# A change to a kernel

A Trainium2 kernel in Tile for eight cores. Each change is traced through the code before it is run; then its result is given, and at the end why.

## The inputs

From the reference program:

~~~python
D_MODEL = 2048
BATCH = 1
SEQ = 256
DEPTH = 1
GRID_W = 64
HEAD_DIM = 128
N_Q_HEADS = 16
N_KV_HEADS = 4
Q_BLOCK = 128
ROPE_THETA = 10000.0
ROPE_AXIS_DIM = HEAD_DIM // 2
HGRN_HEADS = D_MODEL // 128
HGRN_EXPAND = 128
HGRN_HEAD_V = D_MODEL // HGRN_HEADS
HGRN_CHUNK = 64
D_FF = 4 * D_MODEL
PLE_DIM = 256
EPS = 1e-6
ATTN_Q = N_Q_HEADS * HEAD_DIM
ATTN_KV = N_KV_HEADS * HEAD_DIM
HGRN_K = HGRN_HEADS * HGRN_EXPAND
HGRN_V = HGRN_HEADS * HGRN_HEAD_V
IN_SPLITS = (ATTN_Q, ATTN_KV, ATTN_KV, HGRN_K, HGRN_K, HGRN_K, HGRN_V, HGRN_V, D_MODEL, D_MODEL)
D_IN = ATTN_Q + 2 * ATTN_KV + 3 * HGRN_K + 2 * HGRN_V + 2 * D_MODEL
kernel_name = "hybrid_gqa_axialrope_hgrn2_bidir_gated_merge"
_drawn_inputs = setup_float32
def setup_float32(seed: int = 0) -> dict:
    key = jax.random.key(0)
    ks = jax.random.split(key, 20)
    f32 = jnp.float32
    nrm = lambda k, shape, scale: jax.random.normal(k, shape, f32) * scale
    gain = lambda k, shape: 1.0 + 0.05 * jax.random.normal(k, shape, f32)
    return {
        "x": jax.random.normal(ks[0], (BATCH, SEQ, D_MODEL), f32),
        "p": jax.random.normal(ks[1], (DEPTH, BATCH, SEQ, PLE_DIM), f32),
        "g_mix": gain(ks[2], (DEPTH, D_MODEL)),
        "w_in": nrm(ks[3], (DEPTH, D_MODEL, D_IN), D_MODEL ** -0.5),
        "g_q": gain(ks[4], (DEPTH, HEAD_DIM)),
        "g_k": gain(ks[5], (DEPTH, HEAD_DIM)),
        "w_o_attn": nrm(ks[6], (DEPTH, ATTN_Q, D_MODEL), ATTN_Q ** -0.5),
        "hgrn_lb": nrm(ks[7], (DEPTH + 1, 2, HGRN_K), 0.5),
        "g_hgrn": gain(ks[8], (DEPTH, HGRN_HEAD_V)),
        "w_o_hgrn": nrm(ks[9], (DEPTH, HGRN_V, D_MODEL), HGRN_V ** -0.5),
        "w_out": nrm(ks[10], (DEPTH, D_MODEL, D_MODEL), D_MODEL ** -0.5),
        "g_mlp": gain(ks[11], (DEPTH, D_MODEL)),
        "w_up": nrm(ks[12], (DEPTH, D_MODEL, D_FF), D_MODEL ** -0.5),
        "w_down": nrm(ks[13], (DEPTH, D_FF, D_MODEL), D_FF ** -0.5),
        "g_ple": gain(ks[14], (DEPTH, D_MODEL)),
        "w_ple_gate": nrm(ks[15], (DEPTH, D_MODEL, D_MODEL), D_MODEL ** -0.5),
        "w_ple": nrm(ks[16], (DEPTH, PLE_DIM, D_MODEL), PLE_DIM ** -0.5),
        "g_final": gain(ks[17], (D_MODEL,)),
    }
def setup_float32(seed=0):
    import zlib
    import numpy as np
    out = dict(_drawn_inputs(seed))
    spreads = {}
    factors = {'g_q': 8.0, 'g_k': 8.0, 'hgrn_lb': 3.826, 'g_hgrn': 3.318, 'g_ple': 26.018}
    for name, (base, spread) in spreads.items():
        noise = np.random.default_rng([zlib.crc32(name.encode()), seed]).standard_normal(out[name].shape)
        drawn = base * np.exp(spread * noise) if base else spread * noise
        out[name] = __import__('jax').numpy.asarray(drawn.astype(out[name].dtype))
    for name, factor in factors.items():
        out[name] = (out[name] * factor).astype(out[name].dtype)
    return out
def setup_inputs():
    return {k: jnp.asarray(v).astype(jnp.bfloat16) for k, v in setup_float32(0).items()}
~~~

## The kernel

This version passes the check below. Parts that the changes do not touch are left out, as marked.

~~~python
import numpy as np
import concourse.bass as bass
from concourse import mybir
from concourse.masks import make_identity
BF = mybir.dt.bfloat16
F32 = mybir.dt.float32
AF = mybir.ActivationFunctionType
ALU = mybir.AluOpType
AX = mybir.AxisListType
S = 256
D = 2048
KT = D // 128
EPS = 1e-6
GRID_W = 64
THETA = 10000.0
GATE_FLOOR = -10.0
SIG_FLOOR = -40.0
OFF = dict(q=0, k=2048, v=2560, qr=3072, ff=5120, fb=7168, i=9216, g=11264, ga=13312, gr=15360)
def input_shard_spec():
    a = ("core_a", "core_b", "hbm")
    return {
        "w_o_attn": (None, None, a),
# ... lines 23 to 33 left out
def rope_consts():
    t = np.arange(S)
    inv = THETA ** (-np.arange(0, 64, 2, dtype=np.float32) / 64.0)
    ar = (t // GRID_W)[:, None].astype(np.float32) * inv[None, :]
    ac = (t % GRID_W)[:, None].astype(np.float32) * inv[None, :]
    c = np.concatenate([np.cos(ar), np.cos(ac)], axis=1)
    s = np.concatenate([np.sin(ar), np.sin(ac)], axis=1)
    cs = np.stack([c, s], axis=1).reshape(2, 128, 2, 64).transpose(1, 0, 2, 3)
    return np.ascontiguousarray(cs.astype(np.float32)).reshape(128, 256)
LEVELS = (64, 32, 16, 8)
def kernel(tc, ins, outs):
    nc = tc.nc
    out = outs[0]
    G = [list(range(8))]
    c_rope = nc.inline_tensor(rope_consts(), name="c_rope")
    c_par = nc.inline_tensor(np.repeat((np.arange(8) % 2).astype(np.float32)[:, None], 128, axis=1), name="c_par")
    with (
        tc.sbuf_pool(name="const", bufs=1) as cp,
        tc.sbuf_pool(name="wts", bufs=8) as wp,
        tc.sbuf_pool(name="rem", bufs=1) as rp,
        tc.sbuf_pool(name="loc", bufs=1) as lp,
        tc.psum_pool(name="mm", bufs=6) as pp,
        tc.psum_pool(name="sm", bufs=2) as sp,
    ):
# ... lines 58 to 61 left out
        def mm_tile(name):
            return pp.tile([128, 512], F32, name=name, tag="mm")
        def sm_tile(name, shape=(128, 512), dt=F32):
            return sp.tile(list(shape), dt, name=name, tag="sm")
        E = mybir.EngineType
        ALL = {E.PE, E.Activation, E.DVE, E.Pool, E.SP}
        def tt(eng, o, a, b, op):
            eng.tensor_tensor(o, a, b, op)
        oa_all = rp.tile([128, 8, 512], BF, name="oa_all")
        oh_all = rp.tile([128, 8, 512], BF, name="oh_all")
        mx_all = [rp.tile([128, 8, 256], BF, name=f"mx_all{b}") for b in range(2)]
        x1_all = [rp.tile([128, 8, 256], BF, name=f"x1_all{b}") for b in range(2)]
        kv_all = mx_all[0]
        x2_all = x1_all
        fin_all = [rp.tile([128, 8, 256], BF, name=f"fin_all{b}") for b in range(2)]
        fs_all = [rp.tile([128, 8, 2], F32, name=f"fs_all{b}") for b in range(2)]
        u_all = [
            [t[:, :, 256 * b:256 * b + 256] for t in (oa_all, oh_all) for b in range(2)],
            [t[:] for t in mx_all + fin_all],
        ]
        ss_all = rp.tile([8, 256], F32, name="ss_all")
        ss_all2 = [rp.tile([8, 128], F32, name=f"ss_allb{b}") for b in range(2)]
        shared = [oa_all, oh_all] + mx_all + x1_all + fin_all + fs_all + [ss_all] + ss_all2
        win = ins["w_in"][0].rearrange("(k p) n -> p k n", p=128)
        with (
            tc.collective(replica_groups=G, shared_outs=[t[:] for t in shared], sems=25) as cc,
            tc.manual_schedule(engines=ALL),
        ):
            sem_i = [0]
            groups_ = {}
            def bcast(dst, src, pattern="R p f -> S p R f", key=None, last=True):
                if key not in groups_:
                    groups_[key] = (cc.sems[sem_i[0]], [], [])
                    sem_i[0] += 1
                sem, incs, dsts = groups_[key]
                incs.append(cc.remote_dma_broadcast_einops(dst, src, remote_sem=sem, repeat=pattern))
                dsts.append(dst)
                if last:
                    cc.wait_inc(sem, sum(incs), acquire=dsts)
                    del groups_[key]
            hT = wp.tile([128, KT, S], BF, name="hT", tag="w")
            nc.vector.memset(hT[:, 0, 0:1], 0.0)
            nc.scalar.preload_act_table_set("natural_log_exp_and_others")
            ident = cp.tile([128, 128], BF, name="ident")
            make_identity(nc, ident[:])
            x_sb = [lp.tile([128, D], BF, name=f"x{i}", tag="t4k", bufs=5) for i in range(2)]
# ... lines 108 to 110 left out
            xown = cp.tile([128, 2, 256], BF, name="xown")
            for i in range(2):
                nc.gpsimd.tensor_copy(xown[:, i], x_sb[i][:, bass.ds(xoff, 256)])
            mask = cp.tile([128, 6, 128], BF, name="mask")
            blk = lp.tile([128, 4, 128], BF, name="blk", tag="t1k", bufs=2)
            nc.gpsimd.memset(blk[:], 1.0)
            for n, b in enumerate(LEVELS):
                v = blk[:, n].rearrange("p (n b) -> p n b", b=b)
                nc.gpsimd.affine_select(out=v, in_=v, compare_op=ALU.is_ge, fill=0.0, base=0, pattern=[[-b, 128 // b], [0, b]], channel_multiplier=1)
                nc.gpsimd.affine_select(out=v, in_=v, compare_op=ALU.is_ge, fill=0.0, base=b - 1, pattern=[[b, 128 // b], [0, b]], channel_multiplier=-1)
            nc.gpsimd.tensor_scalar(mask[:, 0], blk[:, 0], -1.0, 1.0, ALU.mult, ALU.add)
            for n in range(1, 4):
                nc.gpsimd.tensor_tensor(mask[:, n], blk[:, n - 1], blk[:, n], ALU.subtract)
            for n, sg in ((4, 1), (5, -1)):
                nc.gpsimd.affine_select(out=mask[:, n], in_=blk[:, 3], compare_op=ALU.is_ge, fill=0.0, base=0, pattern=[[sg, 128]], channel_multiplier=-sg)
            graw = cp.tile([32, 128], BF, name="graw")
# ... lines 127 to 129 left out
            identf = cp.tile([128, 128], F32, name="identf")
            def after(d, trig):
                if trig is not None:
                    tc.add_manual_dep(
                        d.ins, trig.ins.name,
                        mybir.DependencyInfo(mybir.DependencyClass.Sync, mybir.DependencyReason.DATA), reason="load order",
                    )
            def w_cols(name, off, parts=1):
                w = wp.tile([128, KT, 256], BF, name=name, tag="w")
                n = KT // parts
                for c in range(parts):
                    nc.sync.dma_start(out=w[:, n * c:n * c + n, :], in_=win[:, n * c:n * c + n, bass.ds(pid * 256 + off, 256)])
                return w
            w_ff = w_cols("w_ff", OFF["ff"], 4)
            w_fb = w_cols("w_fb", OFF["fb"], 2)
            rope = lp.tile([128, 2, 2, 64], F32, name="rope", tag="t2k", bufs=6)
            nc.sync.dma_start(out=rope[:].rearrange("p a b c -> p (a b c)"), in_=c_rope[:, :])
            gqk = cp.tile([128, 2, 128], BF, name="gqk")
            nc.sync.dma_start(out=gqk[:, 0, :], in_=ins["g_q"][0].partition_broadcast(128))
            nc.sync.dma_start(out=gqk[:, 1, :], in_=ins["g_k"][0].partition_broadcast(128))
            par = cp.tile([128, 3], F32, name="par")
            nc.sync.dma_start(out=par[:, 0:1], in_=c_par[bass.ds(pid, 1), :].rearrange("o p -> p o"))
            w_qr = w_cols("w_qr", OFF["qr"], 2)
            w_kv = wp.tile([128, KT, 128], BF, name="w_kv", tag="w")
# ... lines 154 to 157 left out
            graw2 = cp.tile([32, 128], BF, name="graw2")
# ... lines 159 to 162 left out
            p_sb = cp.tile([128, 2, 256], BF, name="p_sb")
            nc.sync.dma_start(out=p_sb[:], in_=ins["p"][0, 0].rearrange("(i t) c -> t i c", t=128))
            wple = cp.tile([128, 2, 256], BF, name="wple")
            nc.sync.dma_start(out=wple[:], in_=ins["w_ple"][0].rearrange("(k p) n -> p k n", p=128))
            gfin = cp.tile([128, 256], BF, name="gfin")
            w_ga = wp.tile([128, KT, 256], BF, name="w_ga", tag="w")
            w_gr = wp.tile([128, KT, 256], BF, name="w_gr", tag="w")
            def load_gate(w, key, k0, k1, trig=None):
                after(nc.sync.dma_start(out=w[:, k0:k1], in_=win[:, k0:k1, bass.ds(pid * 256 + OFF[key], 256)]), trig)
            load_gate(w_ga, "ga", 0, 1)
            def w_part(name, key):
                w = wp.tile([128, KT, 256], BF, name=name, tag="w")
                v = ins[key][0].rearrange("(k p) n -> p k n", p=128)
                def load(h, trig):
                    after(nc.sync.dma_start(out=w[:, 8 * h:8 * h + 8], in_=v[:, 8 * h:8 * h + 8, :]), trig)
                return w, load
            def w_full(name, key, trig=None, parts=2):
                w = wp.tile([128, KT, 256], BF, name=name, tag="w")
                n = KT // parts
                v = ins[key][0].rearrange("(k p) n -> p k n", p=128)
                for c in range(parts):
                    after(nc.sync.dma_start(out=w[:, n * c:n * c + n, :], in_=v[:, n * c:n * c + n, :]), trig)
                return w
            w_up, w_dn = [], []
            def load_up_k(w, c, k0, k1, trig):
                after(nc.sync.dma_start(out=w[:, k0:k1], in_=ins["w_up"][0].rearrange("(k p) n -> p k n", p=128)[:, k0:k1, 256 * c:256 * c + 256]), trig)
            def load_up_half(w, c, h, trig):
                after(nc.sync.dma_start(out=w[:, 8 * h:8 * h + 8], in_=ins["w_up"][0].rearrange("(k p) n -> p k n", p=128)[:, 8 * h:8 * h + 8, 256 * c:256 * c + 256]), trig)
            def load_dn(c, trig=None):
                w = wp.tile([128, 2, 8, 256], BF, name=f"w_dn{c}", tag="w")
                v = ins["w_down"][0].rearrange("(r c h p) n -> p c h r n", r=8, c=4, h=2)
                for h in range(2):
                    after(nc.sync.dma_start(out=w[:, h], in_=v[:, c, h]), trig)
                w_dn.append(w)
            gT = cp.tile([128, 32], F32, name="gT")
            tps = []
            groups = ((0, 4), (4, 4), (8, 4), (12, 2), (14, 2))
            for k0, nk in groups:
                tp = pp.tile([128, 4, 256], BF, name="tp", tag="mm")
                tps.append(tp)
                for j in range(nk):
                    nc.tensor.transpose(tp[:, j, 0:128], x_sb[0][:, 128 * (k0 + j):128 * (k0 + j) + 128], ident[:])
            gps = sm_tile("gps", (128, 1024), BF)
            nc.tensor.transpose(gps[:, 0:32], graw[:], ident[0:32, 0:32])
            nc.vector.tensor_copy(gT[:], gps[:, 0:32])
            nc.vector.tensor_copy(identf[:], ident[:])
            onesc = cp.tile([128, 1], BF, name="onesc")
            nc.vector.memset(onesc[:], 1.0)
            ones8 = cp.tile([8, 128], F32, name="ones8")
            nc.vector.memset(ones8[:], 1.0)
            onesf = lp.tile([128, 128], F32, name="onesf", tag="sq", bufs=2)
            nc.vector.memset(onesf[:], 1.0)
            ones16 = cp.tile([128, 16], F32, name="ones16")
            nc.vector.memset(ones16[:], 1.0)
            mhalf = cp.tile([128, 1], F32, name="mhalf")
            nc.vector.memset(mhalf[:], -0.5)
            mean8 = cp.tile([8, 1], F32, name="mean8")
            nc.vector.memset(mean8[:], 1.0 / D)
            epsc = cp.tile([128, 1], F32, name="epsc")
            nc.vector.memset(epsc[:], EPS)
            C = lp.tile([128, 2, 2, S + 4], F32, name="C")
            nc.vector.memset(C[:, :, :, 0:1], 0.0)
            def rsqrt_mean(dst, ss, n):
                nc.scalar.activation(dst, ss, AF.Ln, scale=1.0 / n, bias=epsc[0:dst.shape[0], :])
                nc.scalar.activation(dst, dst, AF.Exp, scale=-0.5)
            st = cp.tile([128, 4, 2], F32, name="st")
            junk = lp.tile([128, D], BF, name="junk", tag="t4k", bufs=5)
            nc.scalar.activation(junk[:], x_sb[0][:], AF.Square, accum_out=st[:, 0, 0:1])
            for n, (k0, nk) in enumerate(groups):
                tp = tps[n]
                for j in range(nk):
                    nc.tensor.transpose(tp[:, j, 128:256], x_sb[1][:, 128 * (k0 + j):128 * (k0 + j) + 128], ident[:])
                for j in range(nk):
                    k = k0 + j
                    if n in (1, 4):
                        nc.scalar.activation(hT[:, k, :], tp[:, j, :], AF.Copy, scale=gT[:, k:k + 1])
                    else:
                        nc.vector.tensor_scalar(hT[:, k, :], tp[:, j, :], gT[:, k:k + 1], None, ALU.mult)
            junk = lp.tile([128, D], BF, name="junk", tag="t4k", bufs=5)
            nc.scalar.activation(junk[:, 0:1024], x_sb[1][:, 0:1024], AF.Square, accum_out=st[:, 0, 1:2])
            nc.vector.scalar_tensor_tensor(
                junk[:, 1024:2048], x_sb[1][:, 1024:2048], 1.0, x_sb[1][:, 1024:2048], ALU.mult, ALU.mult, accum_out=st[:, 3, 0:1],
            )
            nc.vector.tensor_tensor(st[:, 0, 1:2], st[:, 0, 1:2], st[:, 3, 0:1], ALU.add)
            rsqrt_mean(st[:, 1], st[:, 0], D)
            rs, rs2, lnrs = st[:, 1], st[:, 2], st[:, 3]
            nc.scalar.activation(lnrs, rs, AF.Ln)
            diag = lp.tile([128, 2, 128], F32, name="diag", tag="t1k", bufs=2)
# ... lines 251 to 254 left out
            lbw = cp.tile([128, 4, 4], F32, name="lbw")
# ... lines 256 to 259 left out
            nc.scalar.activation(ltmp, ltmp, AF.Ln, bias=1.0)
            nc.scalar.activation(lb, ltmp, AF.Exp, scale=-1.0)
            nc.vector.tensor_scalar(omlb, lb, -1.0, 1.0, ALU.mult, ALU.add)
            nc.vector.tensor_scalar(nomlb, lb, 1.0, None, ALU.subtract)
            def proj_T(ps, w, j):
                for k in range(KT):
                    nc.tensor.matmul(
                        ps[:, 256 * j:256 * j + 256], lhsT=w[:, k, 128 * j:128 * j + 128], rhs=hT[:, k, :],
                        start=(k == 0), stop=(k == KT - 1),
                    )
            def proj_t(ps, o_, w, i, ks=range(KT)):
                for k in ks:
                    nc.tensor.matmul(
                        ps[:, o_:o_ + 256], lhsT=hT[:, k, 128 * i:128 * i + 128], rhs=w[:, k, :],
                        start=(k == 0), stop=(k == KT - 1),
                    )
            def sig_chain(t):
                nc.scalar.activation(t, t, AF.Exp, scale=-1.0)
                nc.scalar.activation(t, t, AF.Ln, bias=1.0)
                nc.scalar.activation(t, t, AF.Exp, scale=-1.0)
            ropeg = cp.tile([128, 2, 2, 2, 128], F32, name="ropeg")
            gneg = cp.tile([128, 2, 128], BF, name="gneg")
            nc.gpsimd.tensor_scalar(gneg[:], gqk[:], -1.0, None, ALU.mult)
            def halves(ap):
                return ap.rearrange("p (a h c) -> p a h c", a=2, h=2)
# ... lines 285 to 291 left out
            rsB = cp.tile([128, S], F32, name="rsB")
            rsB2 = rsB[:].unsqueeze(1).to_broadcast([128, 2, S])
            ef = lp.tile([128, 2, 2, S], F32, name="ef", tag="t4k", bufs=5)
            l1 = lp.tile([128, 2, 2, S], F32, name="l1", tag="t4k", bufs=5)
            l2 = lp.tile([128, 2, 2, S], F32, name="l2", tag="t4k", bufs=5)
            kk = lp.tile([128, 2, 2, S], BF, name="kk")
            psf = [mm_tile("ps_f") for d in range(2)]
            proj_T(psf[0], w_ff, 0)
            proj_T(psf[0], w_ff, 1)
            pr_ = sm_tile("ps_rs")
            for i in range(2):
                nc.tensor.matmul(pr_[:, 128 * i:128 * i + 128], lhsT=onesf[:], rhs=diag[:, i], start=True, stop=True)
            proj_T(psf[1], w_fb, 0)
            proj_T(psf[1], w_fb, 1)
            ps_kv = [mm_tile(f"ps_kv{i}") for i in range(2)]
            nc.vector.tensor_copy(rsB[:], pr_[:, 0:S])
            qn = lp.tile([128, 2, 3, 128], F32, name="qn", tag="t3k", bufs=2)
            qb = lp.tile([128, 2, 3, 128], F32, name="qb", tag="t3k", bufs=2)
            qsq = lp.tile([128, 128], F32, name="qsq")
            qst = lp.tile([128, 2, 3, 2], F32, name="qst")
            qkn = lp.tile([128, 2, 2, 128], BF, name="qkn")
            ps_q = [mm_tile(f"ps_q{i}") for i in range(2)]
            kvb = lp.tile([128, 2, 128], BF, name="kvb")
            kvl = lp.tile([128, 2, 2, 128], BF, name="kvl")
            def rope_sq(i, n):
                ps, c0 = (ps_q[i], 128 * n) if n < 2 else (ps_kv[i], 0)
                nc.scalar.activation(qsq[:], ps[:, c0:c0 + 128], AF.Square, accum_out=qst[:, i, n, 0:1])
            def rope_rs(i, ns):
                sl = slice(ns[0], ns[-1] + 1)
                nc.scalar.activation(qst[:, i, sl, 1], qst[:, i, sl, 0], AF.Ln, scale=rs2[:, i:i + 1], bias=epsc[:])
                nc.scalar.activation(qst[:, i, sl, 1], qst[:, i, sl, 1], AF.Exp, scale=-0.5, bias=lnrs[:, i:i + 1])
            def rope_part(i, n):
                ps, c0 = (ps_q[i], 128 * n) if n < 2 else (ps_kv[i], 0)
                nc.vector.tensor_tensor(qn[:, i, n], ps[:, c0:c0 + 128], ropeg[:, i, n // 2, 0], ALU.mult)
                for hf in range(2):
                    o_ = qb[:, i, n].rearrange("p (a h c) -> p a h c", a=2, h=2)[:, :, hf]
                    x_ = ps[:, c0:c0 + 128].rearrange("p (a h c) -> p a h c", a=2, h=2)[:, :, 1 - hf]
                    s_ = ropeg[:, i, n // 2, 1].rearrange("p (a h c) -> p a h c", a=2, h=2)[:, :, hf]
                    nc.vector.tensor_tensor(o_, x_, s_, ALU.mult)
            def kv_part(i):
                rope_sq(i, 2)
                nc.scalar.activation(qst[:, i, 2, 1:2], qst[:, i, 2, 0:1], AF.Ln, scale=rs2[:, i:i + 1], bias=epsc[:])
                nc.scalar.activation(qst[:, i, 2, 1:2], qst[:, i, 2, 1:2], AF.Exp, scale=par[:, 2:3], bias=lnrs[:, i:i + 1])
                return nc.vector.tensor_scalar(kvb[:, i], qn[:, i, 2], qst[:, i, 2, 1:2], None, ALU.mult)
            def mask_kv():
                nc.vector.tensor_scalar(par[:, 1:2], par[:, 0:1], -1.0, 1.0, ALU.mult, ALU.add)
                nc.vector.tensor_scalar(par[:, 2:3], par[:, 1:2], -0.5, None, ALU.mult)
                nc.vector.tensor_scalar(ropeg[:, :, 1, 0], ropeg[:, :, 1, 0], par[:, 1:2], par[:, 0:1], ALU.mult, ALU.add)
                nc.vector.tensor_scalar(ropeg[:, :, 1, 1], ropeg[:, :, 1, 1], par[:, 1:2], None, ALU.mult)
            def scan(d):
                for h in range(2):
                    nc.vector.tensor_tensor_scan(C[:, d, h, 1:S + 1], l2[:, d, h], l1[:, d, h], 0.0, ALU.add, ALU.subtract)
            for d in range(2):
                nc.vector.tensor_tensor(ef[:, d], psf[d][:].rearrange("p (h t) -> p h t", h=2), rsB2, ALU.mult)
# ... lines 346 to 348 left out
                else:
                    scan(0)
                nc.scalar.activation(ef[:, d], ef[:, d], AF.Exp, scale=-1.0)
                nc.scalar.activation(l1[:, d], ef[:, d], AF.Ln, bias=1.0)
                for h in range(2):
                    nc.scalar.activation(l2[:, d, h], ef[:, d, h], AF.Ln, bias=1.0, scale=lb[:, 2 * d + h:2 * d + h + 1])
            qt, kt_, larg = {}, {}, {}
            def lev_args(eng, b, ds=(0, 1)):
                npair = S // (2 * b)
                if b not in larg:
                    larg[b] = lp.tile([128, 2, 2, S], F32, name="lev_a", tag="t4k", bufs=5)
                arg = larg[b]
                for d in ds:
                    for h in range(2):
                        def half(shift, f):
                            v = C[:, d, h, shift:shift + S].rearrange("p (n f b) -> p n f b", f=2, b=b)
                            return v[:, :, f]
                        ref = C[:, d, h, 0:S].rearrange("p (n f b) -> p n f b", f=2, b=b)[:, :, 1, 0:1].to_broadcast([128, npair, b])
                        def dst(qk, f):
                            return arg[:, qk, h].rearrange("p (n f b) -> p n f b", f=2, b=b)[:, :, f]
                        if d == 0:
                            tt(eng, dst(0, 1), half(1, 1), ref, ALU.subtract)
                            tt(eng, dst(1, 0), ref, half(1, 0), ALU.subtract)
                        else:
                            tt(eng, dst(0, 0), ref, half(0, 0), ALU.subtract)
                            tt(eng, dst(1, 1), half(0, 1), ref, ALU.subtract)
            def lev_exp(b):
                e = lp.tile([128, 2, 2, S], BF, name="lev_e", tag="t2k", bufs=6)
                nc.scalar.activation(e[:], larg[b][:], AF.Exp)
                return e
            def lev_mult(b, e, eng=nc.vector):
                qt[b] = lp.tile([128, 2, S], BF, name=f"qt{b}", tag="q1k", bufs=10)
                kt_[b] = lp.tile([128, 2, S], BF, name=f"kt{b}", tag="q1k", bufs=10)
                eng.tensor_tensor(qt[b][:], qq[:], e[:, 0], ALU.mult)
                for h in range(2):
                    for f in range(2):
                        v = lambda ap: ap.rearrange("p (n f b) -> p n f b", f=2, b=b)[:, :, f]
                        eng.tensor_tensor(v(kt_[b][:, h]), v(kk[:, f, h]), v(e[:, 1, h]), ALU.mult)
            def leaf_args(eng):
                lf = lp.tile([128, 2, 2, S], F32, name="lf", tag="t4k", bufs=5)
# ... lines 389 to 403 left out
            lev_args(nc.gpsimd, 64, (1,))
            nc.scalar.activation(ef[:], l1[:], AF.Exp, scale=-1.0)
            ps = mm_tile("ps_qr")
            proj_T(ps, w_qr, 0)
# ... lines 408 to 414 left out
            qx = lp.tile([128, 2, S], F32, name="qx", tag="t2k", bufs=6)
            qe = lp.tile([128, 2, S], F32, name="qe", tag="t2k", bufs=6)
# ... lines 417 to 419 left out
            for d in range(2):
                for h in range(2):
                    j = 2 * d + h
                    nc.vector.tensor_scalar(kk[:, d, h], ef[:, d, h], nomlb[:, j:j + 1], omlb[:, j:j + 1], ALU.mult, ALU.add)
            for i in range(2):
                rope_part(i, 2)
                nc.vector.tensor_tensor(qn[:, i, 2], qn[:, i, 2], qb[:, i, 2], ALU.add)
            for i in range(2):
                g_kv = kv_part(i)
            bcast(kv_all[:], kvb[:].rearrange("p i d -> p (i d)"))
            load_gate(w_ga, "ga", 1, 16, g_kv)
            load_gate(w_gr, "gr", 0, 16, g_kv)
# ... lines 432 to 435 left out
            for i in range(2):
# ... lines 437 to 442 left out
                if i == 0:
                    qq = lp.tile([128, 2, S], BF, name="qq")
                    nc.vector.tensor_tensor(qq[:], qx[:], qe[:], ALU.mult)
                    lep = lp.tile([128, 2, 2, S], BF, name="lev_e", tag="t2k", bufs=6)
                    nc.scalar.activation(lep[:], lf[:], AF.Exp)
                    lem = lp.tile([128, 2, 2, S], BF, name="lev_e", tag="t2k", bufs=6)
                    nc.scalar.activation(lem[:], lf[:], AF.Exp, scale=-1.0)
            lq = lp.tile([128, 2, 2, S], BF, name="lq", tag="t2k", bufs=6)
            lk = lp.tile([128, 2, 2, S], BF, name="lk", tag="t2k", bufs=6)
# ... lines 452 to 461 left out
            vv = lp.tile([128, 2, 256], BF, name="vv")
            gx = lp.tile([128, 2, 256], F32, name="gx")
            ge = lp.tile([128, 2, 256], F32, name="ge", tag="t4k", bufs=5)
# ... lines 465 to 469 left out
            qkT = lp.tile([128, 3, S], BF, name="qkT")
            tp = sm_tile("tpq", (128, 1024), BF)
            for n in range(3):
                for i in range(2):
# ... lines 474 to 478 left out
            for i in range(2):
                nc.scalar.activation(vv[:, i], ps_i[i][:, 0:256], AF.Copy, scale=rs[:, i:i + 1])
            lev_mult(32, e32, nc.gpsimd)
            proj_t(ps_g[1], 0, w_g, 1, range(0, 8))
# ... lines 483 to 485 left out
            pr = lp.tile([128, 2, 2, S], BF, name="pr", tag="t2k", bufs=6)
            mxs = lp.tile([128, 2, 2, 2], F32, name="mxs")
            for h in range(2):
                ps = mm_tile("ps_s")
                for i in range(2):
                    nc.tensor.matmul(ps[:, 256 * i:256 * i + 256], lhsT=qkT[:, h, 128 * i:128 * i + 128], rhs=qkT[:, 2, :], start=True, stop=True)
                nc.vector.tensor_reduce(mxs[:, h, 0], ps[:].rearrange("p (i k) -> p i k", i=2), axis=AX.X, op=ALU.max, negate=False)
                nc.vector.tensor_tensor(mxs[:, h, 0], mxs[:, h, 0], qst[:, :, h, 1], ALU.mult)
                for i in range(2):
                    nc.scalar.activation(
                        pr[:, h, i], ps[:, 256 * i:256 * i + 256], AF.Exp, bias=mxs[:, h, 0, i:i + 1], scale=qst[:, i, h, 0:1],
                        accum_out=mxs[:, h, 1, i:i + 1],
                    )
            proj_t(ps_g[1], 0, w_g, 1, range(8, 16))
            def gx_evac(i):
                nc.vector.tensor_scalar(gx[:, i], ps_g[i][:, 0:256], rs[:, i:i + 1], None, ALU.mult)
                nc.vector.tensor_scalar(ge[:, i], gx[:, i], SIG_FLOOR, None, ALU.max)
# ... lines 503 to 508 left out
            gT2 = cp.tile([128, 32], F32, name="gT2")
            gps = sm_tile("gps2", (128, 1024), BF)
            nc.tensor.transpose(gps[:, 0:32], graw2[:], ident[0:32, 0:32])
            nc.vector.tensor_copy(gT2[:], gps[:, 0:32])
            sig_chain(ge[:])
            nc.gpsimd.tensor_tensor(gx[:], gx[:], ge[:], ALU.mult)
            gs = lp.tile([128, 2, 2, S], F32, name="gs")
            def gate_evac(n, j, src):
                nc.vector.tensor_tensor(gs[:, n, j], src, rsB[:], ALU.mult)
                nc.vector.tensor_scalar(gs[:, n, j], gs[:, n, j], SIG_FLOOR, None, ALU.max)
            ps_ga = [mm_tile(f"ps_ga{j}") for j in range(2)]
            ps_gr = [mm_tile(f"ps_gr{j}") for j in range(2)]
            def proj_gate(ps, w, j, ks=range(KT)):
                for k in ks:
                    nc.tensor.matmul(ps[j][:, 0:256], lhsT=w[:, k, 128 * j:128 * j + 128], rhs=hT[:, k, :], start=(k == 0), stop=(k == KT - 1))
            proj_gate(ps_ga, w_ga, 0)
            cross = lp.tile([128, 2, 2, 128], BF, name="cross", tag="t1k", bufs=2)
            ps = mm_tile("ps_x")
            for h in range(2):
                for i in range(2):
                    nc.tensor.matmul(
                        ps[:, 256 * h + 128 * i:256 * h + 128 * i + 128],
                        lhsT=kt_[128][:, h, 128 * (1 - i):128 * (1 - i) + 128], rhs=qt[128][:, h, 128 * i:128 * i + 128],
                        start=True, stop=True,
                    )
            nc.scalar.activation(cross[:].rearrange("p h i t -> p (h i t)"), ps[:], AF.Copy)
            proj_gate(ps_ga, w_ga, 1, range(0, 8))
            lev_mult(8, e8)
            scm = [lp.tile([128, 2, 6, 128], BF, name=f"scm{i}", tag="t3k", bufs=2) for i in range(2)]
            def scores(i):
                sl = slice(128 * i, 128 * i + 128)
                for h in range(2):
                    ps = mm_tile("ps_l")
                    for n, b in enumerate(LEVELS):
                        nc.tensor.matmul(ps[:, 128 * n:128 * n + 128], lhsT=kt_[b][:, h, sl], rhs=qt[b][:, h, sl], start=True, stop=True)
                    nc.vector.tensor_tensor(scm[i][:, h, 0:4].rearrange("p n t -> p (n t)"), ps[:], mask[:, 0:4].rearrange("p n t -> p (n t)"), ALU.mult)
                ps = mm_tile("ps_lf")
                for h in range(2):
                    for d in range(2):
                        nc.tensor.matmul(ps[:, 256 * h + 128 * d:256 * h + 128 * d + 128], lhsT=lk[:, d, h, sl], rhs=lq[:, d, h, sl], start=True, stop=True)
                nc.vector.tensor_tensor(
                    scm[i][:, :, 4:6], ps[:].rearrange("p (h n t) -> p h n t", h=2, n=2),
                    mask[:, 4:6].unsqueeze(1).to_broadcast([128, 2, 2, 128]), ALU.mult,
                )
            prT = lp.tile([128, 2, 2, S], BF, name="prT")
            o_at = cp.tile([128, 2, S], BF, name="o_at")
            for h in range(2):
                tp = sm_tile("tpp", (128, 1024), BF)
                for kt in range(2):
                    for i in range(2):
# ... lines 559 to 567 left out
            w_oh = w_full("w_oh", "w_o_hgrn")
            bcast(oa_all[:], o_at[:].rearrange("p h t -> p (h t)"))
            w_ot = w_part("w_ot", "w_out")
            w_ot[1](0, g_oa)
# ... lines 572 to 575 left out
            on = lp.tile([128, 2, 2, 128], BF, name="on", tag="t1k", bufs=2)
            ost = lp.tile([128, 2, 2, 2], F32, name="ost")
            o_hg = cp.tile([128, 2, 2, 128], BF, name="o_hg")
            ps_o = []
            def on_tile(i):
                for h in range(2):
                    nc.vector.scalar_tensor_tensor(
                        on[:, i, h], ps_o[i][:, 128 * h:128 * h + 128], ost[:, i, h, 1:2], gx[:, i, 128 * h:128 * h + 128], ALU.mult, ALU.mult,
                    )
            def o_tile(i):
                ps = mm_tile("ps_o")
                for h in range(2):
                    o_ = ps[:, 128 * h:128 * h + 128]
                    nc.tensor.matmul(o_, lhsT=cross[:, h, i], rhs=vv[:, 1 - i, 128 * h:128 * h + 128], start=True, stop=False)
                    for n in range(6):
                        nc.tensor.matmul(o_, lhsT=scm[i][:, h, n], rhs=vv[:, i, 128 * h:128 * h + 128], start=False, stop=(n == 5))
                for h in range(2):
                    nc.scalar.activation(qsq[:], ps[:, 128 * h:128 * h + 128], AF.Square, accum_out=ost[:, i, h, 0:1])
                rsqrt_mean(ost[:, i, :, 1], ost[:, i, :, 0], 128)
                ps_o.append(ps)
            def oh_send(i):
                tp = sm_tile("tpo", (128, 1024), BF)
                for h in range(2):
                    nc.tensor.transpose(tp[:, 128 * h:128 * h + 128], on[:, i, h], ident[:])
                g = nc.vector.tensor_scalar(o_hg[:, i].rearrange("p h t -> p (h t)"), tp[:, 0:256], gT2[:, 4:5], None, ALU.mult)
                bcast(oh_all[:, :, 256 * i:256 * i + 256], o_hg[:, i].rearrange("p h t -> p (h t)"))
                return g
            o_tile(0)
# ... lines 604 to 614 left out
            def y_proj(ps, c0, w, rhs, j):
                for k in range(KT):
                    r, hh = divmod(k, 2)
                    nc.tensor.matmul(
                        ps[:, c0:c0 + 128], lhsT=w[:, k, 128 * j:128 * j + 128], rhs=rhs(r, hh),
                        start=(k == 0), stop=(k == KT - 1),
                    )
            def ya_proj(b, j):
                y_proj(ya[b], 128 * j, w_oa, lambda r, hh: oa_all[:, r, 256 * hh + 128 * b:256 * hh + 128 * b + 128], j)
            ya_proj(0, 0)
            g_oh = oh_send(1)
            w_up.append(wp.tile([128, KT, 256], BF, name="w_up0", tag="w"))
            w_up.append(wp.tile([128, KT, 256], BF, name="w_up1", tag="w"))
# ... lines 628 to 634 left out
            x1 = [lp.tile([128, 2, 128], F32, name=f"x1_{b}", tag="q1k", bufs=10) for b in range(2)]
            x1g = [cp.tile([128, 2, 128], BF, name=f"x1g{b}") for b in range(2)]
            mixd = [cp.tile([128, 2, 128], BF, name=f"mixd{b}") for b in range(2)]
            for b in range(2):
# ... lines 639 to 642 left out
                ma = lp.tile([128, 2, 128], F32, name="ma", tag="t2k", bufs=6)
                nc.vector.tensor_tensor(ma[:], ya[b][:, 0:256].rearrange("p (j t) -> p j t", j=2), gs[:, 0, :, tb], ALU.mult)
                for j in range(2):
                    yh = mm_tile("ps_yh")
                    y_proj(yh, 0, w_oh, lambda r, hh: oh_all[:, r, 256 * b + 128 * hh:256 * b + 128 * hh + 128], j)
                    mb = lp.tile([128, 128], F32, name="mb", tag="t2k", bufs=6)
                    nc.vector.tensor_tensor(mb[:], yh[:, 0:128], gs[:, 1, j, tb], ALU.mult)
                    g_mx = nc.vector.tensor_tensor(mixd[b][:, j], mb[:], ma[:, j], ALU.add)
                bcast(mx_all[b][:], mixd[b][:].rearrange("p j t -> p (j t)"))
                for k0, k1 in (((2, 8), (8, 15)), ((15, 16),))[b]:
                    load_up_k(w_up[1], 1, k0, k1, g_mx)
            w_up.append(wp.tile([128, KT, 256], BF, name="w_up2", tag="w"))
            load_up_k(w_up[2], 2, 0, 3, g_mx)
            tpe = sm_tile("tpe", (128, 1024), BF)
            for k in range(2):
                for i in range(2):
                    nc.tensor.transpose(tpe[:, 256 * k + 128 * i:256 * k + 128 * i + 128], p_sb[:, i, 128 * k:128 * k + 128], ident[:])
            pT = cp.tile([128, 2, S], BF, name="pT")
            pw = cp.tile([128, 2, 256], F32, name="pw")
            nc.vector.tensor_copy(pT[:].rearrange("p k t -> p (k t)"), tpe[:, 0:512])
            ssl = cp.tile([1, 256], F32, name="ssl", tag="sslm")
            ssl2 = [cp.tile([1, 128], F32, name=f"sslb{b}", tag="ssl", bufs=2) for b in range(2)]
            sq = {}
            def sumsq_sq(key, src):
                sq[key] = lp.tile([128, 2, 128], BF, name="sq", tag="sq", bufs=2)
                nc.scalar.activation(sq[key][:], src, AF.Square)
            def sumsq_send(key, loc, dst):
                pq = sm_tile("pq")
                for j in range(2):
                    nc.tensor.matmul(pq[0:1, 0:128], lhsT=onesc[:], rhs=sq[key][:, j], start=(j == 0), stop=(j == 1))
                nc.vector.tensor_copy(loc[:], pq[0:1, 0:128])
                bcast(dst[:], loc[:], "R p f -> S (R p) f")
            def sumsq_recv(dst, src, power):
                pq = sm_tile("pq2")
                nc.tensor.matmul(pq[:, 0:256], lhsT=ones8[:], rhs=src[:], start=True, stop=True)
                nc.scalar.activation(dst, pq[:, 0:256], AF.Ln, scale=1.0 / D, bias=epsc[:])
                nc.scalar.activation(dst, dst, AF.Exp, scale=power)
            ps_pw = mm_tile("ps_pw")
            for b in range(2):
                for j in range(2):
                    ps = mm_tile("ps_x1")
                    o_ = ps[:, 0:128]
                    nc.tensor.matmul(o_, lhsT=xown[:, b, 128 * j:128 * j + 128], rhs=ident[:], start=True, stop=False)
                    for k in range(KT):
                        r, hh = divmod(k, 2)
                        nc.tensor.matmul(o_, lhsT=w_ot[0][:, k, 128 * j:128 * j + 128], rhs=mx_all[b][:, r, 128 * hh:128 * hh + 128], start=False, stop=(k == KT - 1))
                    g_x1 = nc.vector.tensor_scalar(x1g[b][:, j], o_, gT2[:, j:j + 1], None, ALU.mult)
                    nc.scalar.activation(x1[b][:, j], o_, AF.Copy)
                bcast(x1_all[b][:], x1g[b][:].rearrange("p j t -> p (j t)"))
                if b == 0:
                    load_up_k(w_up[2], 2, 3, 9, g_x1)
                    load_up_k(w_up[2], 2, 9, 16, g_x1)
                    w_up.append(wp.tile([128, KT, 256], BF, name="w_up3", tag="w"))
                    load_up_half(w_up[3], 3, 0, g_x1)
                    load_up_half(w_up[3], 3, 1, g_x1)
                sumsq_sq(b, x1[b][:])
                if b == 0:
                    for i in range(2):
# ... lines 701 to 704 left out
            r2 = lp.tile([128, 256], F32, name="r2", tag="q1k", bufs=10)
            x2 = [cp.tile([128, 2, 128], BF, name=f"x2_{b}") for b in range(2)]
            x1h = [lp.tile([128, 2, 128], F32, name=f"x1h{b}", tag="q1k", bufs=10) for b in range(2)]
            x2g = [cp.tile([128, 2, 128], BF, name=f"x2g{b}") for b in range(2)]
            fs = [cp.tile([128, 256], BF, name=f"fs{b}") for b in range(2)]
            fss = [cp.tile([128, 2], F32, name=f"fss{b}") for b in range(2)]
            r3 = [cp.tile([128, 1], F32, name=f"r3{b}") for b in range(2)]
            def up(b, hook, loads):
                u = lp.tile([128, 8, 128], BF, name="u", tag="t2k", bufs=6)
                for c2 in range(4):
# ... lines 715 to 724 left out
                    ur = lp.tile([128, 256], F32, name="ur", tag="t1k", bufs=2)
                    nc.scalar.activation(ur[:], ps[:, 0:256], AF.Relu)
                    g_u = nc.vector.tensor_tensor(u[:, 2 * c2:2 * c2 + 2].rearrange("p c t -> p (c t)"), ps[:, 0:256], ur[:], ALU.mult)
                    bcast(u_all[b][c2], u[:, 2 * c2:2 * c2 + 2].rearrange("p c t -> p (c t)"), key=("u", b, max(c2, 1 - b)), last=(b == 1 or c2 > 0))
                    if c2 in loads:
                        load_dn(loads[c2], g_u)
            def x1_half(b):
                for j in range(2):
                    nc.vector.tensor_scalar(x1h[b][:, j], x1[b][:, j], gT2[:, 2 + j:3 + j], None, ALU.mult)
            tx, wg = {}, []
            def x2_send(b, ps, js):
                for j in js:
                    tx[b, j] = lp.tile([128, 128], F32, name="tx", tag="tx", bufs=2)
                    g_d = nc.vector.tensor_tensor(tx[b, j][:], ps[j][:, 0:128], r2[:, 128 * b:128 * b + 128], ALU.mult)
                    nc.vector.scalar_tensor_tensor(x2g[b][:, j], tx[b, j][:], gT2[:, 2 + j:3 + j], x1h[b][:, j], ALU.mult, ALU.add)
                lo, hi = 128 * js[0], 128 * js[-1] + 128
                if b == 0:
                    wg[0][1](1, g_d)
                    after(nc.sync.dma_start(out=gfin[:], in_=ins["g_final"][:].partition_broadcast(128)), g_d)
                bcast(x2_all[b][:, :, lo:hi], x2g[b][:].rearrange("p j t -> p (j t)")[:, lo:hi])
            def x2_keep(b):
                for j in range(2):
                    nc.vector.tensor_tensor(x2[b][:, j], tx[b, j][:], x1[b][:, j], ALU.add)
            def r3_recv(b):
                pq = sm_tile("pq3")
                nc.tensor.matmul(pq[:, 0:1], lhsT=ss_all2[b][:], rhs=mean8[:], start=True, stop=True)
                nc.vector.tensor_scalar(r3[b][:], pq[:, 0:1], EPS, None, ALU.add)
                nc.gpsimd.tensor_tensor(r3[b][:], r3[b][:], mhalf[:], ALU.pow)
            def x2_tok(b):
                ps = mm_tile("ps_x2t")
                for j in range(2):
                    nc.tensor.matmul(ps[:, 128 * j:128 * j + 128], lhsT=x2[b][:, j], rhs=ident[:], start=True, stop=True)
                return ps
            r4 = [lp.tile([128, 2], F32, name=f"r4{b}") for b in range(2)]
            def r4_recv(b):
                fj = lp.tile([128, 16], F32, name="fj", tag="fj", bufs=2)
                nc.vector.scalar_tensor_tensor(
                    fj[:], fs_all[b][:].rearrange("p r n -> p (r n)"), EPS / 16, ones16[:], ALU.add, ALU.mult, accum_out=r4[b][:, 0:1],
                )
                nc.gpsimd.tensor_tensor(r4[b][:, 1:2], r4[b][:, 0:1], mhalf[:], ALU.pow)
            def final(b, parts):
                ot = lp.tile([128, 8, 256], BF, name="ot", tag="t4k", bufs=5)
                n = 8 // parts
                for c in range(parts):
                    sl = slice(n * c, n * c + n)
                    nc.vector.tensor_scalar(ot[:, sl], fin_all[b][:, sl], r4[b][:, 1:2], None, ALU.mult)
                    q = nc.scalar if c % 2 else nc.sync
                    q.dma_start(out=out[0, 128 * b:128 * b + 128, 256 * n * c:256 * n * c + 256 * n], in_=ot[:, sl].rearrange("p r f -> p (r f)"))
            def send_ss():
                pq = sm_tile("pq")
                for b in range(2):
                    for j in range(2):
                        nc.tensor.matmul(pq[0:1, 128 * b:128 * b + 128], lhsT=onesc[:], rhs=sq[b][:, j], start=(j == 0), stop=(j == 1))
                nc.vector.tensor_copy(ssl[:], pq[0:1, 0:256])
                bcast(ss_all[:], ssl[:], "R p f -> S (R p) f")
            up(0, send_ss, {0: 1, 1: 2})
            x1_half(0)
# ... lines 782 to 784 left out
            nc.scalar.preload_act_table_set("sigmoid_and_others")
            def dn_mm(ps, b, c, js):
                for h in range(2):
                    for r in range(8):
                        for j in js:
                            g = nc.tensor.matmul(
                                ps[j][:, 0:128], lhsT=w_dn[c][:, h, r, 128 * j:128 * j + 128],
                                rhs=u_all[b][c][:, r, 128 * h:128 * h + 128],
                                start=(c == 0 and h == 0 and r == 0), stop=(c == 3 and h == 1 and r == 7),
                            )
                return g
            ps_d = [[mm_tile(f"ps_d{b}") for j in range(2)] for b in range(2)]
            for c in range(3):
                dn_mm(ps_d[0], 0, c, (0, 1))
            g_dn = dn_mm(ps_d[1], 1, 0, (0, 1))
            wg.append(w_part("w_pg", "w_ple_gate"))
            wg[0][1](0, g_dn)
            dn_mm(ps_d[0], 0, 3, (0, 1))
            x2_send(0, ps_d[0], (0, 1))
            x2_keep(0)
            sumsq_sq(2, x2[0][:])
            for c in range(1, 3):
                dn_mm(ps_d[1], 1, c, (0, 1))
            sumsq_send(2, ssl2[0], ss_all2[0])
            xt0 = x2_tok(0)
            for j in range(2):
                dn_mm(ps_d[1], 1, 3, (j,))
                x2_send(1, ps_d[1], (j,))
            x2_keep(1)
            sumsq_sq(3, x2[1][:])
            z = [lp.tile([128, 256], F32, name="z", tag="t1k", bufs=2) for b in range(2)]
            halves_ = [slice(128 * c, 128 * c + 128) for c in range(2)]
            whole = slice(0, 256)
            def z_sig(b, c):
                nc.scalar.activation(z[b][:, c], ps_z[b][c.start // 128][:, 0:128], AF.Sigmoid, scale=r3[b][:])
            def z_mul(b, c):
                nc.vector.tensor_tensor(z[b][:, c], z[b][:, c], pw[:, b, c], ALU.mult)
            def z_add(b, xt, c):
                nc.vector.tensor_tensor(z[b][:, c], z[b][:, c], xt[:, c], ALU.add)
            def z_gain(b, c):
                nc.vector.tensor_tensor(fs[b][:, c], z[b][:, c], gfin[:, c], ALU.mult)
            def z_sq(b, c, n):
                fq = lp.tile([128, 256], BF, name="fq", tag="sq", bufs=2)
                nc.scalar.activation(fq[:, c], z[b][:, c], AF.Square, scale=float(D) ** -0.5, accum_out=fss[b][:, n:n + 1])
            def z_mm(ps, b, order, c, first, last):
                for n, (r, hh) in enumerate(order):
                    nc.tensor.matmul(
                        ps[c][:, 0:128], lhsT=x2_all[b][:, r, 128 * hh:128 * hh + 128], rhs=wg[0][0][:, 2 * r + hh, halves_[c]],
                        start=(first and n == 0), stop=(last and n == len(order) - 1),
                    )
            lo = [(r, hh) for r in range(4) for hh in range(2)]
            hi = [(r, hh) for r in range(4, 8) for hh in range(2)]
            ps_z = [[mm_tile(f"ps_z0{c}") for c in range(2)]]
            for c in range(2):
                z_mm(ps_z[0], 0, lo, c, True, False)
            r3_recv(0)
            z_mm(ps_z[0], 0, hi, 0, False, True)
            sumsq_send(3, ssl2[1], ss_all2[1])
            z_mm(ps_z[0], 0, hi, 1, False, True)
            for c in range(2):
                z_sig(0, halves_[c])
            ps_z.append([mm_tile(f"ps_z1{c}") for c in range(2)])
            for c in range(2):
                z_mm(ps_z[1], 1, [(r, 0) for r in range(8)], c, True, False)
            xt1 = x2_tok(1)
            for c in range(2):
                z_mul(0, halves_[c])
                z_add(0, xt0, halves_[c])
                z_sq(0, halves_[c], c)
            bcast(fs_all[0][:], fss[0][:])
            z_gain(0, whole)
            bcast(fin_all[0][:], fs[0][:])
            r3_recv(1)
            for c in range(2):
                z_mm(ps_z[1], 1, [(r, 1) for r in range(8)], c, False, True)
            r4_recv(0)
            for c in range(2):
                z_sig(1, halves_[c])
            z_mul(1, halves_[0])
            z_add(1, xt1, halves_[0])
            z_mul(1, halves_[1])
            z_gain(1, halves_[0])
            bcast(fin_all[1][:, :, halves_[0]], fs[1][:, halves_[0]], key="f1", last=False)
            z_sq(1, halves_[0], 0)
            z_add(1, xt1, halves_[1])
            z_sq(1, halves_[1], 1)
            z_gain(1, halves_[1])
            bcast(fs_all[1][:], fss[1][:])
            bcast(fin_all[1][:, :, halves_[1]], fs[1][:, halves_[1]], key="f1")
            final(0, 2)
            r4_recv(1)
            final(1, 4)
~~~

## The check

Each version is built for the chip and then run in the instruction-level simulator with its race detector on. The run must end, and the outputs must be finite and agree with the reference within bounds. A version can fail by a data race, a semaphore race, a deadlock, NaN or inf, wrong values, a read of memory that it has not written, or a refusal by the build. The simulator fills memory that was never written with NaN and refuses most reads of bytes that still belong to an earlier tile. Tile gives a tile its slot at its first write; tiles of one tag take their slots in the order in which the code first writes them, while other ready work may be reordered; a deadlock over slots is found when the kernel is built. The race detector takes semaphore waits and drains, with what follows from them, as order. Queue order serves between TensorE's matmuls and transposes, except in the row-tile case below; on another engine it does not order a compute instruction's write after an earlier compute instruction's read, whatever the distance. It also counts as data races, when nothing orders them, two engines on one PSUM bank and 32-partition quadrant, reads included; two matmuls from different row tiles of one tiling mode into one bank and quadrant; and two Pool instructions in which different Q7 cores both read or both write the same 16 partitions, the cores being counted from each operand's start partition. A wait on an engine's compute instruction covers its earlier compute instructions. Most reads of SBUF or PSUM bytes last written under another tensor's name are refused, padding included.

## Change 1, to the kernel above

~~~diff
--- before.py
+++ after.py
@@ -80,7 +80,7 @@
             [t[:] for t in mx_all + fin_all],
         ]
         ss_all = rp.tile([8, 256], F32, name="ss_all")
-        ss_all2 = [rp.tile([8, 128], F32, name=f"ss_allb{b}") for b in range(2)]
+        ss_all2 = [rp.tile([128, 8, 1], F32, name=f"ss_allb{b}") for b in range(2)]
         shared = [oa_all, oh_all] + mx_all + x1_all + fin_all + fs_all + [ss_all] + ss_all2
         win = ins["w_in"][0].rearrange("(k p) n -> p k n", p=128)
         with (
@@ -216,8 +216,6 @@
             nc.vector.memset(ones16[:], 1.0)
             mhalf = cp.tile([128, 1], F32, name="mhalf")
             nc.vector.memset(mhalf[:], -0.5)
-            mean8 = cp.tile([8, 1], F32, name="mean8")
-            nc.vector.memset(mean8[:], 1.0 / D)
             epsc = cp.tile([128, 1], F32, name="epsc")
             nc.vector.memset(epsc[:], EPS)
             C = lp.tile([128, 2, 2, S + 4], F32, name="C")
@@ -661,17 +659,11 @@
             pw = cp.tile([128, 2, 256], F32, name="pw")
             nc.vector.tensor_copy(pT[:].rearrange("p k t -> p (k t)"), tpe[:, 0:512])
             ssl = cp.tile([1, 256], F32, name="ssl", tag="sslm")
-            ssl2 = [cp.tile([1, 128], F32, name=f"sslb{b}", tag="ssl", bufs=2) for b in range(2)]
+            ssl2 = [cp.tile([128, 1], F32, name=f"sslb{b}") for b in range(2)]
             sq = {}
             def sumsq_sq(key, src):
                 sq[key] = lp.tile([128, 2, 128], BF, name="sq", tag="sq", bufs=2)
                 nc.scalar.activation(sq[key][:], src, AF.Square)
-            def sumsq_send(key, loc, dst):
-                pq = sm_tile("pq")
-                for j in range(2):
-                    nc.tensor.matmul(pq[0:1, 0:128], lhsT=onesc[:], rhs=sq[key][:, j], start=(j == 0), stop=(j == 1))
-                nc.vector.tensor_copy(loc[:], pq[0:1, 0:128])
-                bcast(dst[:], loc[:], "R p f -> S (R p) f")
             def sumsq_recv(dst, src, power):
                 pq = sm_tile("pq2")
                 nc.tensor.matmul(pq[:, 0:256], lhsT=ones8[:], rhs=src[:], start=True, stop=True)
@@ -746,14 +738,18 @@
                 for j in range(2):
                     nc.vector.tensor_tensor(x2[b][:, j], tx[b, j][:], x1[b][:, j], ALU.add)
             def r3_recv(b):
-                pq = sm_tile("pq3")
-                nc.tensor.matmul(pq[:, 0:1], lhsT=ss_all2[b][:], rhs=mean8[:], start=True, stop=True)
-                nc.vector.tensor_scalar(r3[b][:], pq[:, 0:1], EPS, None, ALU.add)
+                fj = lp.tile([128, 16], F32, name="fj", tag="fj", bufs=2)
+                nc.vector.scalar_tensor_tensor(
+                    fj[:, 0:8], ss_all2[b][:].rearrange("p r n -> p (r n)"), EPS / 8, ones16[:, 0:8], ALU.add, ALU.mult, accum_out=r3[b][:],
+                )
                 nc.gpsimd.tensor_tensor(r3[b][:], r3[b][:], mhalf[:], ALU.pow)
             def x2_tok(b):
                 ps = mm_tile("ps_x2t")
                 for j in range(2):
                     nc.tensor.matmul(ps[:, 128 * j:128 * j + 128], lhsT=x2[b][:, j], rhs=ident[:], start=True, stop=True)
+                xq = lp.tile([128, 256], BF, name="xq", tag="sq", bufs=2)
+                nc.scalar.activation(xq[:], ps[:, 0:256], AF.Square, scale=float(D) ** -0.5, accum_out=ssl2[b][:])
+                bcast(ss_all2[b][:], ssl2[b][:])
                 return ps
             r4 = [lp.tile([128, 2], F32, name=f"r4{b}") for b in range(2)]
             def r4_recv(b):
@@ -802,16 +798,13 @@
             dn_mm(ps_d[0], 0, 3, (0, 1))
             x2_send(0, ps_d[0], (0, 1))
             x2_keep(0)
-            sumsq_sq(2, x2[0][:])
             for c in range(1, 3):
                 dn_mm(ps_d[1], 1, c, (0, 1))
-            sumsq_send(2, ssl2[0], ss_all2[0])
             xt0 = x2_tok(0)
             for j in range(2):
                 dn_mm(ps_d[1], 1, 3, (j,))
                 x2_send(1, ps_d[1], (j,))
             x2_keep(1)
-            sumsq_sq(3, x2[1][:])
             z = [lp.tile([128, 256], F32, name="z", tag="t1k", bufs=2) for b in range(2)]
             halves_ = [slice(128 * c, 128 * c + 128) for c in range(2)]
             whole = slice(0, 256)
@@ -839,14 +832,13 @@
                 z_mm(ps_z[0], 0, lo, c, True, False)
             r3_recv(0)
             z_mm(ps_z[0], 0, hi, 0, False, True)
-            sumsq_send(3, ssl2[1], ss_all2[1])
+            xt1 = x2_tok(1)
             z_mm(ps_z[0], 0, hi, 1, False, True)
             for c in range(2):
                 z_sig(0, halves_[c])
             ps_z.append([mm_tile(f"ps_z1{c}") for c in range(2)])
             for c in range(2):
                 z_mm(ps_z[1], 1, [(r, 0) for r in range(8)], c, True, False)
-            xt1 = x2_tok(1)
             for c in range(2):
                 z_mul(0, halves_[c])
                 z_add(0, xt0, halves_[c])
~~~

### Trace

1. Hunks in order.
 - `ss_all2`: `[8, 128]` F32 becomes `[128, 8, 1]` F32 in `rp`.
 - `mean8` and its memset are removed.
 - `ssl2`: `[1, 128]` with tag `ssl` becomes `[128, 1]` F32 in `cp`, without a tag argument.
 - `sumsq_send` is removed (two `sm` tiles, two copies, two broadcasts).
 - `r3_recv`: a matmul and an add become one DVE `scalar_tensor_tensor` with `accum_out=r3[b][:]` and a junk `fj` tile.
 - `x2_tok`: gains an ACT Square into `xq` (tag `sq`) with `accum_out=ssl2[b][:]`, then a broadcast.
 - Calls `sumsq_sq(2)`, `sumsq_sq(3)` and both sends are dropped.
 - `x2_tok(1)` moves before the second `hi` half of `ps_z[0]`.

2. Arithmetic. `matmul(ps[:, 128 * j:...], lhsT=x2[b][:, j], rhs=ident[:])` gives token on the partition and 256 features on the free axis. The Square uses `scale=float(D) ** -0.5`, so `ssl2[b][t]` is the sum over 256 features of x²/2048. Eight cores each own 256 features, which makes 2048. The receiver computes (value + EPS/8)·1 and sums 8 columns: mean square plus EPS. The Pool `ALU.pow` with -0.5 follows as before. The old matmul also produced token-on-partition `[128,1]`, and `z_sig` takes `scale=r3[b][:]` per token. Rounding changes only toward fewer bf16 squares. The values agree.

3. Broadcast shape. The default pattern `"R p f -> S p R f"` with source `[128, 1]` needs a destination `[128, 8, 1]`, which is what `ss_all2` now is. The sibling `fs_all` is `[128, 8, 2]` from `[128, 2]`. Rank r lands in column r, 4 bytes at offset 4r, and the eight columns are disjoint, so all 8 values the DVE reads are written. The Trainium skill's DMA page gives 512 B as a line-rate size; 4-byte runs cost speed. How `remote_dma_broadcast_einops` treats f = 1 is not printed.

4. Semaphores. Each `bcast` with a fresh key takes one of 25. Two sends left and two broadcasts entered, so the number taken is unchanged; only the numbering shifts, identically on every core. `wait_inc(sem, sum(incs), acquire=dsts)` names the new destination. Its reader is now DVE instead of PE, which is the arrangement of `fs_all` and `r4_recv`. Each semaphore still has one group of increments.

5. Could a core wait for a peer that waits for it? For b = 0: the send needs PE `x2_tok(0)` and ACT Square, both ahead of `r3_recv(0)` in program order, and `x2[0]` comes from DVE `x2_keep(0)`, earlier still. For b = 1: `x2_keep(1)` precedes `r3_recv(0)` on DVE. PE reaches `x2_tok(1)` after z matmuls that need only `x2_all[0]`, sent long before. The Square on ACT comes ahead of `z_sig(0)`, so it does not wait for r3. `r3_recv(1)` comes after both. Every receive depends only on sends earlier in the same program on all cores, so no cycle forms.

6. PSUM slots, tag `mm`, 6 banks. After `x2_send(0)` its two `ps_d[0]` tiles are done. At `xt0`: `ps_d[1]` two, `xt0` one. `ps_z00` and `ps_z01` make 5. By `xt1`, `x2_send(1)` has read `ps_d[1]`; live are `xt0`, two z, `xt1`, making 4. `ps_z10` and `ps_z11` make 6. That fits even though `xt0` stays until `z_add(0, ...)`, and everything those releases need precedes the new writes. Tag `sm` loses four tiles, which only relieves it.

7. Bank conflict: `xt0` is now read by ACT (Square) and by DVE (`z_add`). The PSUM page of the Trainium skill says even two reads on one bank and quadrant collide. Are they ordered? DVE order is `z_mul(0, ...)` and then `z_add(0, xt0, ...)`; `z_mul` reads `z[0]`, written by `z_sig(0)` on ACT, so DVE waits on that. ACT order is Square of `xt0`, Square of `xt1`, `z_sig(0)`. A wait on an ACT instruction covers its earlier ones, so both Squares are finished before any `z_add`. The PE writes of `xt0` and `xt1` precede the Squares by a true data dependency, and the interleaved z matmuls use other tiles, hence other banks.

8. Tag `sq`, 2 slots: `onesf`, `sq[0]`, `sq[1]`, `xq`, `xq`, then four `fq`. Each is 512 bytes per partition. The first `xq` takes a slot whose last reader was a PE matmul (`send_ss`), far earlier and tracked as a release; `xq` itself has no reader. No tile awaiting a reader is displaced. `tx` and `z` keep their sequence.

9. Tag `fj`, 2 slots, now four uses: `r3(0)`, `r3(1)`, `r4(0)`, `r4(1)`. All writes are from DVE and nothing reads them, so the third use only overwrites dead output and needs the release of the first, which its own write satisfies. `r3` is written by the DVE accumulator and then read and rewritten by Pool; that cross-engine dependency is on the named tile.

10. Operand legality. The Square reads PSUM on ACT; it writes bf16 SBUF and an fp32 `[128,1]` accumulator, as `z_sq` does in form. The `scalar_tensor_tensor` has two SBUF inputs, both starting at partition 0, so the two-quadrant hang in the Trainium skill's Vector page is not met. Shapes `fj[:, 0:8]`, 8 flattened columns and `ones16[:, 0:8]` match. `ones16` is memset early. Space: `ss_all2` and `ssl2` each shrink per partition from 512 bytes before padding.

11. Leftover names. `mean8`'s only printed reader was the removed matmul. `sumsq_send`'s printed callers are gone; `send_ss` uses `onesc` and `ssl` still. Lines 701 to 704, 715 to 724 and 782 to 784 are left out; whether one of them uses a removed name is not visible. `ssl2[b]` is written by the accumulator before its broadcast reads it. The two `ssl2` tiles carry distinct names, `sslb0` and `sslb1`, like `fss`.

12. Weighing. No printed line yields a fault. The riskiest new access is the ACT read of `xt0` and `xt1` in banks that DVE also reads; it is closed by `z_mul` waiting on `z_sig`, which follows both Squares on ACT. The remaining doubt is the 4-byte broadcast and the unseen lines. The forecast is a pass.

Verdict before the run: it passes the check (chance of passing: 87 in 100).

### Result

The version passed the check.

## Why change 1 passed

A near version failed with a data race:

~~~text
concourse.bass_interp.WorkerRaceCondition: Worker process crashed during simulation: 2 (exit code 1), 3 (exit code 1), 4 (exit code 1), 6 (exit code 1), 7 (exit code 1), 8 (exit code 1)
Worker 2 raised bass_rust.RaceCondition: Multi-core race on fin_all0_124: prior op issued by core 1, current op issued by core 4 (detected on core 1)
WRITE(fin_all0_124) without proper synchronization with prior op READ(fin_all0_124) which is core 1 PE instruction #2147, but this WRITE is only synchronized with core 1 PE instructions through #2127.
[cut]
~~~

From that version to this one:

~~~diff
--- before.py
+++ after.py
@@ -799,7 +799,7 @@
             x2_send(0, ps_d[0], (0, 1))
             x2_keep(0)
-            dn_mm(ps_d[1], 1, 1, (0, 1))
+            for c in range(1, 3):
+                dn_mm(ps_d[1], 1, c, (0, 1))
             xt0 = x2_tok(0)
-            dn_mm(ps_d[1], 1, 2, (0, 1))
             for j in range(2):
                 dn_mm(ps_d[1], 1, 3, (j,))
~~~

`fin_all[0]` has two uses. As `u_all[1][2]` it holds squared-ReLU activations that `dn_mm(ps_d[1], 1, 2, (0, 1))` reads on PE. Later every core pushes `bcast(fin_all[0][:], fs[0][:])` into it. A core must not push before its peers' reads are done.

The order comes through another exchange. The push needs `z_sig(0)`, which takes `r3[0]`, and `r3_recv(0)` reads `ss_all2[0]`. `wait_inc` by itself holds no engine, but this read of a buffer named in `acquire=` waits for the full count, so the sender then holds every peer's contribution. Each contribution is the ACT Square of `xt0`, which waits for the PE matmuls of `x2_tok(0)`. Those stand after `for c in range(1, 3)`. Waiting on a PE instruction covers its earlier ones (stated by the check; the skill's PSUM page says matmuls complete in program order).

The near version issued the c = 2 matmuls after `x2_tok(0)`. The message fits: core 4's write met core 1's PE read #2147, with order known only through #2127. Likely #2127 belongs to `x2_tok(0)` and #2147 to the c = 2 product.

In the earlier kernel `sumsq_send(2, ssl2[0], ss_all2[0])`, after the same loop, did this job. `fin_all[1]`, read at c = 3, is covered alike by `x2_tok(1)` and `r3_recv(1)`.

On a chip. No chip run of this version is shown, and a pass in the simulator leaves that open.

The trace in hindsight. One clause is false: step 4 says that the semaphore numbering shifts. The two new broadcasts stand between the same neighbouring broadcasts as the two removed sends, so every exchange keeps its semaphore; nothing in the verdict rests on this. The pass was forecast without its main reason: step 5 followed sends and receives for a cycle only, and step 12 ranked the `xt0` bank highest. No step noticed that `fin_all[0]` is also `u_all[1][2]`, or asked what holds a peer's push behind this core's c = 2 reads. Step 7 does close the ACT and DVE reads of one bank.

Step 3's doubt about a one-column broadcast and step 11's about left-out lines using removed names are settled for the build and simulator by the pass.

To carry over. When an exchange is moved or replaced between cores, list shared buffers that are reused later, and check that each core's send which permits a peer's overwrite still follows that core's last read of the buffer.
